# A change to a kernel

A Trainium2 kernel in raw Bass. Each change is traced through the code before it is run; then its result is given, and at the end why.

## The inputs

From the reference program:

~~~python
D_MODEL = 1024
BATCH = 1
SEQ = 128
DEPTH = 2
DEC_BATCH = 1
DEC_SEQ = 512
PAST_LEN = 256
GRID_W = 64
HEAD_DIM = 64
MIX_WIDTH = D_MODEL
GROUP_WIDTH = MIX_WIDTH // 4
GROUP_HEADS = GROUP_WIDTH // HEAD_DIM
GLA_HEADS = GROUP_HEADS
GLA_LOWRANK = 16
GLA_TAU = 16.0
GLA_CHUNK = 64
SWA_HEADS = GROUP_HEADS
SWA_KV_HEADS = 2
SWA_WINDOW = 128
SWA_BLOCK = 128
NA_HEADS = GROUP_HEADS
NA_KH = 8
NA_KW = 16
GDN_HEADS = GROUP_HEADS
GDN_CONV = 3
GDN_CHUNK = 64
D_FF = 2816
N_EXPERTS = 8
TOP_K = 2
D_FF_EXPERT = 1024
N_DENSE = (DEPTH + 1) // 2
N_MOE = DEPTH // 2
ROPE_BASE = 10000.0
CTX_BLOCK = 128
EPS = 1e-6
NEG_INF = -1e30
SWA_KV_WIDTH = SWA_KV_HEADS * HEAD_DIM
IN_SPLITS = [GROUP_WIDTH] * 4 + [GLA_LOWRANK] * 2 + [GROUP_WIDTH, SWA_KV_WIDTH, SWA_KV_WIDTH] + [GROUP_WIDTH] * 3 + [GROUP_WIDTH] * 4 + [GDN_HEADS] * 4
IN_COLS = sum(IN_SPLITS)
kernel_name = 'hybrid_parallel_heads_diffusion_step'
~~~

The reference program's inputs, by name, type and shape:

~~~text
x_prompt: float32 [1, 128, 1024]
x_sample: float32 [1, 512, 1024]
cache_swa_k: float32 [1, 2, 2, 256, 64]
cache_swa_v: float32 [1, 2, 2, 256, 64]
cache_na_k: float32 [1, 2, 4, 256, 64]
cache_na_v: float32 [1, 2, 4, 256, 64]
state_gla: float32 [1, 2, 2, 4, 64, 64]
state_gdn: float32 [1, 2, 2, 4, 64, 64]
c: float32 [1, 1024]
c_ctx: float32 [1024]
w_mod: float32 [2, 1024, 6144]
b_mod: float32 [2, 6144]
norm1_g: float32 [2, 1024]
norm2_g: float32 [2, 1024]
w_in: float32 [2, 1024, 3376]
w_out: float32 [2, 1024, 1024]
gla_wup: float32 [2, 2, 16, 256]
gla_bup: float32 [2, 2, 256]
gla_onorm: float32 [2, 64]
swa_qnorm: float32 [2, 64]
swa_knorm: float32 [2, 64]
swa_sink: float32 [2, 4]
na_qnorm: float32 [2, 64]
na_knorm: float32 [2, 64]
na_rpb: float32 [2, 4, 15, 31]
gdn_conv: float32 [2, 3, 768]
gdn_alog: float32 [2, 2, 4]
gdn_dtbias: float32 [2, 2, 4]
gdn_onorm: float32 [2, 64]
ffn_w1: float32 [1, 1024, 2816]
ffn_w3: float32 [1, 1024, 2816]
ffn_w2: float32 [1, 2816, 1024]
moe_router: float32 [1, 1024, 8]
moe_w1: float32 [1, 8, 1024, 1024]
moe_w3: float32 [1, 8, 1024, 1024]
moe_w2: float32 [1, 8, 1024, 1024]
~~~

## The kernel

This version passes the check below. Parts that the changes do not touch are left out, as marked.

~~~python
from contextlib import ExitStack
import numpy as np
import concourse.bass as bass
from concourse import mybir
F32 = mybir.dt.float32
BF16 = mybir.dt.bfloat16
F16 = mybir.dt.float16
ALU = mybir.AluOpType
ACT = mybir.ActivationFunctionType
AX = mybir.AxisListType
P = 128
D = 1024
KT = D // P
NP_TOK, NS_TOK = 128, 512
T = NP_TOK + NS_TOK
# ... lines 16 to 24 left out
WCOL = 256
SLOT = KT * WCOL
NSLOT = 4
W_SCALE = 512.0
N_MOD, N_IN, N_OUT = 6 * D // WCOL, 12, D // WCOL
DENSE_ITEMS = FF // WCOL
EXPERT_ITEMS = 4
CAP = 128
# ... lines 33 to 36 left out
V_COLS = 384
AQ, AK, AV, SMALL, AR, SQ, SK, NQ, NK, DQ, DK, DV, DR = 0, 2, 4, 6, 7, 9, 11, 12, 14, 16, 18, 20, 22
NBLK = 24
R_BETA, R_DEC = 32, (64, 96)
C_N1, C_N2, C_BMOD, C_BUP, C_AON, C_SQN, C_SKN, C_SINK, C_NQN, C_NKN, C_CONV, C_ALOG, C_DTB, C_DON, C_EPS, C_ONE, \
    C_ZERO = 0, 8, 16, 64, 68, 69, 70, 71, 75, 76, 77, 95, 96, 97, 98, 99, 100
NPAR = 101
OA, OB, OC, OD = 0, 2, 4, 6
def build(nc, A):
    with ExitStack() as ctx:
        def sb(name, shape, dt=F32):
            return ctx.enter_context(nc.sbuf_tensor(name, shape, dt))
        def sem(name):
            return ctx.enter_context(nc.semaphore(name))
        xT = sb("xT", [P, KT, T])
        hT = sb("hT", [P, KT, T])
        pj = sb("pj", [P, NBLK, T])
        vtok = sb("vtok", [P, 5, V_COLS])
# ... lines 55 to 57 left out
        ident = sb("ident", [P, P])
# ... lines 59 to 72 left out
        par = sb("par", [P, DEPTH, NPAR])
        wup = sb("wup", [32, DEPTH, 4, P])
        cT = sb("cT", [P, KT, 2])
        mod = sb("mod", [P, 48, 2])
        s1 = sb("s1", [P, 2, KT, 2])
# ... lines 78 to 81 left out
        before = sb("before", [P, P], BF16)
        tokid = sb("tokid", [P, 5], F16)
        block_expert = sb("block_expert", [P, BLOCKS], mybir.dt.int32)
        ps = ctx.enter_context(nc.psum_tensor("ps", [P, 8 * 512], F32))
        cossin = hT[:, 6:8, 0:NS_TOK]
        cE = hT[:, :, 0:2]
        wk = work[:, :, :].rearrange("p a b -> p (a b)")
# ... lines 89 to 95 left out
        def bank(n, w=512):
            return ps[:, n * 512:n * 512 + w]
        def halves(region, n):
            return region.bitcast(F16)[:, 0:n], region.bitcast(F16)[:, n:2 * n]
        def split_slot(phase, n):
            at = (wk[:, 0:SLOT], wk[:, SLOT:2 * SLOT], scr[:, 0:SLOT], scr[:, SLOT:2 * SLOT])
# ... lines 102 to 111 left out
        def slot3(n):
            return ring[:, n % NSLOT, :].rearrange("p (k c) -> p k c", k=KT)
        def slot2(n):
            return ring[:, n % NSLOT, :].rearrange("p (c n) -> p c n", c=2)
        c_loaded = sem("c_loaded")
        consts_loaded = sem("consts_loaded")
        w_loaded = [sem(f"w_loaded{i}") for i in range(NSLOT)]
        w_used = sem("w_used")
        w_loaded += [sem(f"w_loaded{i}") for i in range(NSLOT, NRING)]
# ... lines 121 to 127 stand in the diff
            rt_rank slots_ready hrow_copied hrow_stored y_scaled y_summed c_padded row_in row_exp row_scanned
            spread_ready spread_free_v spread_free_a conv_sq conv_sum conv_r ssq_out rstd_ready
            prod_ready prod_free_v prod_free_a hn_sq hn_sum hn_r w_high h_high h_low proj_done
# ... lines 131 to 134 left out
        S = {n: sem(n) for n in names}
        block = ctx.enter_context(nc.Block())
        met = {"pe": 0, "dve": 0, "act": 0}
        def meet(who, eng):
# ... lines 139 to 152 stand in the diff
            n += 3 * DENSE_ITEMS if l == 0 else 0
        def uses(n):
            return n // NSLOT + 1
# ... lines 156 to 190 left out
        def split_hi(act, phase, n, shift=0, hshift=0):
            act.wait_ge(w_loaded[n % NSLOT], shift * 16 + 16 * uses(n))
            nc.scalar.mul(split_slot(phase, n)[0], ring[:, n % NSLOT, :], W_SCALE).then_inc(S["w_high"], 1)
            n_hi["act"] += 1
        def split_lo(dve, phase, n, shift=0, hshift=0):
            n_hi["dve"] += 1
            dve.wait_ge(S["w_high"], hshift + n_hi["dve"])
            nc.vector.scalar_tensor_tensor(split_slot(phase, n)[1], ring[:, n % NSLOT, :], W_SCALE,
                                           split_slot(phase, n)[0], ALU.mult, ALU.subtract).then_inc(w_used, 1)
        def split_act(act, phase):
            hi, lo = split_h(phase)
            for a in range(0, KT, 4):
                nc.scalar.copy(hi[:, a:a + 4, :], hT[:, a:a + 4, :]).then_inc(S["h_high"], 1)
        def split_dve(dve, phase):
            hi, lo = split_h(phase)
            for a in range(0, KT, 4):
                n_h["dve"] += 1
                dve.wait_ge(S["h_high"], n_h["dve"])
                nc.vector.tensor_tensor(lo[:, a:a + 4, :], hT[:, a:a + 4, :], hi[:, a:a + 4, :], ALU.subtract)
# ... lines 210 to 214 left out
        def sigmoid(act, l, out, x, scale=1.0):
            zero, one = par[:, l, C_ZERO:C_ZERO + 1], par[:, l, C_ONE:C_ONE + 1]
            nc.scalar.activation(out, x, ACT.Exp, bias=zero, scale=-scale)
            act.drain()
# ... lines 219 to 271 stand in the diff
        def ssq(call):
            return hT[:, 7 if call == 2 else 2, :]
        def square_act(act, call, k):
            if k >= 2:
                act.wait_ge(S["sq_free"], KT * call + k - 1)
            nc.scalar.activation(sq_buf(call, k), xT[:, k, :], ACT.Square, bias=par[:, 0, C_ZERO:C_ZERO + 1],
                                 scale=1.0).then_inc(S["sq_ready"], 1)
        def square_sum_dve(dve, call, k):
            dve.wait_ge(S["sq_ready"], KT * call + k + 1)
            if k == 0:
                ins = nc.vector.tensor_copy(ssq(call), sq_buf(call, 0))
            else:
                dve.wait_ge(S["sq_free"], KT * call + k)
                ins = nc.vector.tensor_tensor(ssq(call), ssq(call), sq_buf(call, k), ALU.add)
            ins.then_inc(S["sq_free"], 1)
        def norm_pe(pe, call):
            pe.wait_ge(S["sq_free"], KT * (call + 1))
# ... lines 289 to 295 stand in the diff
            act.wait_ge(S["ssq_out"], call + 1)
            nc.scalar.activation(rstd, pair(0), ACT.Ln, bias=par[:, l, C_EPS:C_EPS + 1], scale=1.0 / D)
            act.drain()
            nc.scalar.activation(rstd, rstd, ACT.Exp, bias=par[:, l, C_ZERO:C_ZERO + 1],
# ... lines 300 to 305 stand in the diff
                                               bias=mod[:, 24 * w + k, s:s + 1], scale=1.0)
# ... lines 307 to 319 stand in the diff
                                                             ALU.mult, ALU.mult)
                    ins.then_inc(S["xs_ready"], 1)
                if k > 0 and call < 3:
                    dve.wait_ge(S["hi_ready"], KT * call + k)
                    for s, (a, b) in enumerate(STREAMS):
                        ins = nc.vector.scalar_tensor_tensor(lo[:, k - 1, a:b], hT[:, k - 1, a:b],
                                                             mod[:, 24 * w + k - 1, s:s + 1], hi[:, k - 1, a:b],
                                                             ALU.add, ALU.subtract)
                    ins.then_inc(S["hk_ready"], 1)
            for phase, n in after_it:
                split_lo(dve, phase, n)
# ... lines 331 to 334 left out
        vt = vtok[:, :, :].rearrange("p a b -> p (a b)")
# ... lines 336 to 348 left out
        def product_pe(pe, l, j):
# ... lines 350 to 352 left out
            if j < NBLK:
                n, m = base_in[l] + j // 2, slice(j % 2 * P, j % 2 * P + P)
                pe.wait_ge(w_used, n + 1)
                w = w3k(split_slot("mix", n))
                for a, b in PIECES:
                    for k in range(KT):
                        if j == 0 and a == 0:
                            pe.wait_ge(S["hk_ready"], 2 * KT * l + k + 1)
                        mm = mm3(pair(j % 2)[:, a:b], [x[:, k, m] for x in w], [x[:, k, a:b] for x in hp],
                                 k == 0, k == KT - 1)
            else:
                h, t = divmod(j - NBLK, 5)
                n, at, c1 = base_in[l] + N_IN + h, slice(t * P, t * P + P), (WCOL, V_COLS - WCOL)[h]
                pe.wait_ge(w_used, n + 1)
# ... lines 367 to 376 left out
        def decay_pe(pe, l, d):
            if d == 0:
                pe.wait_ge(S["prod_free_v"], l * HALF + 1)
            else:
                pe.wait_ge(S["decay_read"], 2 * l + 1)
# ... lines 382 to 385 left out
            mm.then_inc(S["decay_ready"], 1)
        def decay_dve(dve, l, d):
            dve.wait_ge(S["decay_ready"], 2 * l + d + 1)
# ... lines 389 to 392 left out
            dve.drain().then_inc(S["decay_read"], 1)
            z = zrows[:, 2 * d:2 * d + 2]
            nc.vector.scalar_tensor_tensor(z, decay[d], 2.0, z, ALU.mult, ALU.subtract).then_inc(S["decay_in"], 1)
        def decay_act(act, l):
            act.wait_ge(S["decay_in"], 2 * l + 2)
            nc.scalar.activation(gla_buf, gla_buf, ACT.Exp, bias=par[:, l, C_ZERO:C_ZERO + 1])
            act.drain()
            nc.scalar.activation(gla_buf, gla_buf, ACT.Ln, bias=par[:, l, C_ONE:C_ONE + 1],
                                 scale=1.0).then_inc(S["decay_ln"], 1)
        def decay_scan_dve(dve, l):
            dve.wait_ge(S["decay_ln"], l + 1)
# ... lines 404 to 462 left out
        def gla_exp_act(act, l, it):
# ... lines 464 to 466 left out
            for d in range(2):
                c = decay[d][:, :, gla_step(it, d)[2]]
                nc.scalar.activation(w4(A_E1)[:, d], c, ACT.Exp, bias=zero, scale=1.0 / 16)
                ins = nc.scalar.activation(w4(A_KI)[:, d], c, ACT.Exp, bias=zero, scale=-1.0 / 16)
            ins.then_inc(S["gla_exp"], 1)
        def gla_front_dve(dve, l, it):
# ... lines 473 to 475 left out
            for d in range(2):
                at = gla_step(it, d)[2]
# ... lines 478 to 482 left out
            for d in range(2):
                a = gla_step(it, d)[1]
                ins = nc.vector.tensor_tensor(w4(A_KE)[:, d], w4(A_KI)[:, d],
                                              gla_dl[:, 2 * d:2 * d + 2, a:a + 1].to_broadcast([P, 2, L]), ALU.mult)
            ins.then_inc(S["gla_front"], 1)
        def gla_front_pe(pe, l, it):
# ... lines 489 to 495 left out
            for d in range(2):
                at = gla_step(it, d)[2]
# ... lines 498 to 505 left out
        def gla_mask_dve(dve, l, it):
            dve.wait_ge(S["gla_pf"], 10 * l + it + 1)
            ins = nc.vector.tensor_tensor(w4(A_AM), bank(4)[:, 0:256].rearrange("p (d g c) -> p d g c", d=2, g=2),
# ... lines 509 to 531 left out
        def gla_state_dve(dve, l, it):
            dve.wait_ge(S["gla_pm"], 10 * l + it + 1)
            dve.drain()
            for d in range(2):
                s, a, at = gla_step(it, d)
# ... lines 537 to 541 left out
                ins = nc.vector.tensor_tensor(o, o, gla_oc(d)[:, 0], ALU.add)
# ... lines 543 to 548 left out
            nc.vector.tensor_tensor(vt3, s_rows, s_rows, ALU.mult).then_inc(S["front_sq"], 1)
# ... lines 550 to 555 left out
            nc.tensor.matmul(bank(7)[:, 0:b - a], blk[:, :], vt[:, a:b], start=True, stop=True).then_inc(S["front_sum"], 1)
# ... lines 557 to 586 left out
            nc.vector.tensor_tensor(tail, n_rows[:, 3], n_rows[:, 3], ALU.mult).then_inc(S["front_sq"], 1)
# ... lines 588 to 599 left out
        def n_ln_act(act, l, i):
            act.wait_ge(S["front_sum"], 6 * l + 5 + i)
            for b in range(2):
                ins = nc.scalar.activation((vrow + [tail])[2 * i + b], pair(2 + b), ACT.Ln, bias=par[:, l, C_EPS:C_EPS + 1],
# ... lines 604 to 861 left out
        PE_AT = interleave([(x,) for x in EARLY], [(x,) for x in LATE])
        DVE_AT, ACT_AT = interleave(DVE_EARLY, DVE_LATE), interleave(ACT_EARLY, ACT_LATE)
        def gdn_wait(eng, kind, l, w, name):
            at = {"gdn_mm": PE_AT, "gdn_el": DVE_AT, "gdn_cp": ACT_AT}[kind]
# ... lines 866 to 870 left out
        (G_E, G_QD, G_AT, G_LV0, G_LV1, G_X, G_XT, G_US, G_W, _, G_KB, _, G_QK, G_KE, G_N) = range(15)
# ... lines 872 to 910 left out
        def cols_pe(pe, l):
# ... lines 912 to 917 left out
            for a in range(10):
                at = slice(a * L, a * L + L)
# ... lines 920 to 945 left out
        def gdn_pe(pe, l, w, x):
            K, Q, V = ((lambda h, g, at, r=r: pj[h, r + g, at]) for r in (DK, DQ, DV))
            if x == "P":
                if w >= 2:
                    gdn_wait(pe, "gdn_el", l, w - 2, "s1")
                for d, g, m, u in gpairs():
                    at, c = gchunk(w, d, m), slice(L * u, L * u + L)
# ... lines 953 to 1050 left out
        def gdn_dve(dve, l, w, i, late):
# ... lines 1052 to 1071 left out
            elif x[0] == "U":
# ... lines 1073 to 1075 left out
                if v < 5:
                    ins = level(w, v + 1)
# ... lines 1078 to 1083 left out
                elif v == 2:
                    kb = gbuf(w, G_KB, 1024).rearrange("p (d g n k c) -> p d k g n c", d=2, g=2, n=2, k=2)
                    for d in range(2):
                        tt(kb[:, d, 0], gdir4(gbank(w, 3), d), gcols(c_beta, w, d), ALU.mult)
                        ins = tt(kb[:, d, 1], gdir4(gbank(w, 2), d), gcols(c_egb, w, d), ALU.mult)
                    ins.then_inc(S["gdn_el"], 1)
                elif v == 3:
                    for d in range(2):
                        ins = tt(gdir4(gbuf(w, G_KE), d), gdir4(gbank(w, 2), d), gcols(c_kec, w, d), ALU.mult)
                    ins.then_inc(S["gdn_el"], 1)
                elif v == 4:
                    ins.then_inc(S["gdn_el"], 1)
                else:
                    for d in range(2):
                        ins = tt(gdir(gbuf(w, G_QD), d), gdir(gbuf(w, G_QD), d), pj[:, DQ:DQ + 2, gtok(w, d)], ALU.mult)
                    ins.then_inc(S["gdn_el"], 1)
            elif x[0] == "X":
                v = int(x[1])
                gdn_wait(dve, "gdn_mm", l, w, x)
                for d in range(2):
# ... lines 1104 to 1108 left out
                    ins = tt(y, y, blocks_of(gbank(w, 1)[:, 256 + 128 * d:384 + 128 * d], v), ALU.subtract)
                ins.then_inc(S["gdn_el"], 1)
# ... lines 1111 to 1113 left out
            elif x[0] == "C":
# ... lines 1115 to 1118 left out
                for d in range(2):
# ... lines 1120 to 1125 left out
                    ins = tt(o, o, gbank(w, 3)[:, 2 * L * d:2 * L * d + 2 * L].rearrange("p (g c) -> p g c", g=2), ALU.add)
                ins.then_inc(S["gdn_el"], 1)
# ... lines 1128 to 1185 left out
        def pv_bank(i):
            return bank(6 + i % 2)
        def pair_scores_pe(pe, l, i):
# ... lines 1189 to 1194 stand in the diff
            if x["ctx"]:
                for p, h in enumerate(HALVES):
                    mm = nc.tensor.matmul(bank(2 + p)[:, 0:PAST], pj[h, x["q"], at], ck[h, x["c"], :], start=True, stop=True)
# ... lines 1198 to 1207 left out
        def pv_pe(pe, l, i):
# ... lines 1209 to 1215 left out
            for j in range(n):
                for p, h in enumerate(HALVES):
                    vc = x["vc"][p]
                    v = vtok[:, x["loc"][j], vc:vc + L] if j < len(x["loc"]) else cv[:, j - len(x["loc"]), vc:vc + L]
                    nc.tensor.matmul(pv_bank(i)[h, 0:P], v, ptbuf(2 * i + p)[:, j * P:(j + 1) * P],
                                     start=(j == 0), stop=(j == n - 1))
            pe.wait_ge(S["r_ready"], l * NPR + i + 1)
            for p, h in enumerate(HALVES):
                mm = nc.tensor.matmul(pv_bank(i)[h, 256:256 + P], att_rec(i)[:, p, :], ident[:, :], start=True, stop=True)
# ... lines 1225 to 1230 stand in the diff
                    pair_scores_pe(pe, l, i + 1)
                probs_pe(pe, l, 2 * i - 1)
                pv_pe(pe, l, i - 2)
                probs_pe(pe, l, 2 * i)
            meet("pe", pe)
        def logits_dve(dve, l, i):
# ... lines 1237 to 1241 left out
            sc = ps[:, 0:1024].rearrange("p (u c) -> p u c", u=2)[:, :, 0:nl]
            if x["t"] == 0:
                ins = nc.vector.tensor_scalar(lg[:, :, 0:nl], sc, L ** -0.5, None, ALU.mult)
            elif x["kind"] == "B":
                m0 = (x["loc"][0] - x["t"] + 1) * P
                nc.vector.scalar_tensor_tensor(lg[:, :, 0:nl], sc, L ** -0.5,
                                               swamask[:, m0:m0 + nl].unsqueeze(1).to_broadcast([P, 2, nl]), ALU.mult, ALU.add)
            else:
# ... lines 1250 to 1255 stand in the diff
            ins.then_inc(S["lg_read"], 1)
            w = n
            if x["kind"] == "B":
                c = C_SINK + x["heads"][0]
                nc.vector.tensor_copy(lg[:, :, n:n + 1], par[:, l, c:c + 3:2].unsqueeze(2))
                w = n + 1
            dve.drain()
            nc.vector.tensor_reduce(att[:, a:a + 2], lg[:, :, 0:w], AX.X, ALU.max)
# ... lines 1264 to 1269 stand in the diff
                if 1 <= i <= NPR:
                    if i >= 3:
                        dve.wait_ge(S["pv_ready"], l * NPR + i - 2)
                    dve.wait_ge(S["p_ready"], l * NU + 2 * i)
                    a = 8 + 2 * ((i - 1) % 2)
                    nc.vector.reciprocal(att_rec(i - 1),
                                         att[:, a:a + 2].unsqueeze(2).to_broadcast([P, 2, L])).then_inc(S["r_ready"], 1)
# ... lines 1277 to 1282 left out
        def attn_act(act, l):
# ... lines 1284 to 1293 left out
            def copy(u):
                if 0 <= u < NU:
# ... lines 1296 to 1299 left out
                    nc.scalar.copy(ptbuf(u)[:, 0:n], ps[:, 4 * 512:4 * 512 + n]).then_inc(S["pt_copied"], 1)
# ... lines 1301 to 1311 left out
            meet("act", act)
        def out_pe(pe, l):
            hp = split_h("mix")
            for d in range(KT):
                n = base_out[l] + d // 2
# ... lines 1317 to 1322 stand in the diff
                    for k in range(KT):
                        mm = mm3(pair(d)[:, a:b], [x[:, k, m] for x in w], [x[:, k, a:b] for x in hp],
                                 k == 0, k == KT - 1)
                mm.then_inc(S["out_ready"], 1)
        def out_act(act, l):
            split_hi(act, "mix", base_out[l])
            split_hi(act, "mix", base_out[l] + 1)
# ... lines 1330 to 1335 left out
        def residual(d, src, g):
            for s, (a, b) in enumerate(STREAMS):
                ins = nc.vector.scalar_tensor_tensor(xT[:, d, a:b], src[:, a:b], mod[:, g + d, s:s + 1],
# ... lines 1339 to 1352 left out
        vt = vtok[:, :, :].rearrange("p a b -> p (a b)")
# ... lines 1354 to 1380 left out
        def msplit(n):
            at = (wk[:, 0:SLOT], wk[:, SLOT:2 * SLOT], scr[:, 0:SLOT], scr[:, SLOT:2 * SLOT], flat[:, 0:SLOT],
# ... lines 1383 to 1393 left out
        def router_pe(pe):
# ... lines 1395 to 1401 left out
            for g in range(10):
# ... lines 1403 to 1415 left out
                mm.then_inc(S["ht_ready"], 1)
        def router_act(act):
            def copy(g):
                act.wait_ge(S["ht_ready"], g + 1)
# ... lines 1420 to 1507 left out
        def onehot_dve(dve, b):
            if b >= 1:
                dve.wait_ge(S["tab_mm"], b)
            for j in range(10):
                ins = nc.vector.tensor_scalar(onehot[:, j, :], count_up, float(CAP * b), slot_f[:, j:j + 1], ALU.add, ALU.is_equal)
# ... lines 1513 to 1537 left out
        def x_dve(dve, b):
            for g in range(2):
                dve.wait_ge(S["xg_high"], 2 * b + g + 1)
                at = slice(4 * g, 4 * g + 4)
# ... lines 1542 to 1556 left out
        def extra_act(act, b):
# ... lines 1558 to 1561 left out
            if b > 10:
                s, half = (b - 11) // 2, (b - 11) % 2
                for j in range(4):
                    ins = nc.scalar.activation(diag[:, j, :], ident[:, :], ACT.Identity, bias=par[:, 1, C_ZERO:C_ZERO + 1],
# ... lines 1566 to 1568 left out
            if b <= 10:
                dst = xtok[:, (b - 1) // 2, 512 * ((b - 1) % 2):512 * ((b - 1) % 2) + 512]
            else:
                dst = g2row[:, s, 512 * half:512 * half + 512]
# ... lines 1573 to 1655 left out
        def hid_act(act, q):
            act.wait_ge(S["t_ready"], q + 1)
            nc.scalar.copy(hid_buf(q)[0].rearrange("p c s -> p (c s)"), bank(6 + q % 2)[:, 0:256]).then_inc(S["hd_high"], 1)
        def y_act(act, b):
# ... lines 1660 to 1662 left out
            for half in range(2):
                nc.scalar.copy(y_sb[:, 512 * half:512 * half + 512], bank(half)).then_inc(S["y_free"], 1)
# ... lines 1665 to 1696 left out
        def hid_dve(dve, q):
            dve.wait_ge(S["hd_high"], q + 1)
            hi, lo = (x.rearrange("p c s -> p (c s)") for x in hid_buf(q))
            nc.vector.tensor_tensor(lo, bank(6 + q % 2)[:, 0:256], hi, ALU.subtract).then_inc(S["hd_low"], 1)
        def moe_dve(dve):
# ... lines 1702 to 1722 left out
            for t in range(5):
# ... lines 1724 to 1729 left out
                nc.vector.tensor_tensor(y, y, xtok[:, t, :], ALU.add).then_inc(S["y_summed"], 1)
        def act_buf(i):
            return w3k(halves(pj[:, 8 + 2 * (i % 2):10 + 2 * (i % 2), :].rearrange("p a b -> p (a b)"), 2 * T), 2)
        def up_pe(pe, n, q0):
            hp = split_h("ffn")
            w = [w3k(split_slot("ffn", n + i)) for i in range(2)]
            for c in range(2):
                for i in range(2):
# ... lines 1738 to 1740 left out
                    if c == 0:
                        pe.wait_ge(w_used, n + i + 1)
                    for a, e in PIECES:
                        for k in range(KT):
                            if q == 0 and a == 0:
                                pe.wait_ge(S["hk_ready"], KT + k + 1)
# ... lines 1747 to 1749 left out
        def down_pe(pe, n, item, q0):
            pe.wait_ge(w_used, n + 1)
            pe.wait_ge(S["hid_ready"], 2 * item + 2)
            w = w3k(split_slot("ffn", n), 2)
            hid = act_buf(item)
# ... lines 1755 to 1760 stand in the diff
                                 [x[:, c, a:e] for x in hid], c == 0, c == 1)
                mm.then_inc(S["f_ready"], 1)
        def up_act(act, item, q0):
            for c in range(2):
                q = q0 + 2 * c
                act.wait_ge(S["f_ready"], q + 1)
                if item > 0:
                    act.wait_ge(S["hid_ready"], 2 * item + c - 1)
                sigmoid(act, 0, pj[:, 12 + c, :], pair(q), 1.0 / W_SCALE).then_inc(S["f_exp"], 1)
        def up_dve(dve, item, q0):
            hi, lo = act_buf(item)
            for c in range(2):
                e = pj[:, 12 + c, :]
                q = q0 + 2 * c
                dve.wait_ge(S["f_exp"], 2 * item + c + 1)
                nc.vector.scalar_tensor_tensor(e, pair(q), 1.0 / W_SCALE, e, ALU.mult,
                                               ALU.mult).then_inc(S["f_free"], 1)
                dve.drain()
                dve.wait_ge(S["f_ready"], q + 2)
                nc.vector.scalar_tensor_tensor(e, pair(q + 1), 1.0 / W_SCALE, e, ALU.mult,
                                               ALU.mult).then_inc(S["f_free"], 1)
                dve.drain()
                nc.vector.tensor_copy(hi[:, c, :], e)
# ... lines 1784 to 1792 stand in the diff
            if q0 == Q_LAST:
                square_sum_dve(dve, 2, KT - 1)
            dve.drain()
        def ffn(up, down, split):
            for n in range(2, 4):
                split(n, None)
            up(0, 0, 0)
            split(4, 4)
            for i in range(DENSE_ITEMS):
                q, more = 4 + 12 * i, i + 2 < DENSE_ITEMS
                if more:
                    split(5 + 3 * i, 12 * i + 4)
                if i + 1 < DENSE_ITEMS:
                    up(i + 1, q, 2 + 3 * i)
                    if more:
                        split(6 + 3 * i, 12 * i + 8)
                        split(7 + 3 * i, 12 * i + 8)
                    else:
                        split(5 + 3 * i, 12 * i + 8)
                    down(i, q + 4, 4 + 3 * i)
                else:
                    down(i, q, 2 + 3 * i)
        def ffn_pe(pe, l):
# ... lines 1816 to 1822 stand in the diff
                if after is not None:
                    act.wait_ge(S["f_ready"], after)
                split_hi(act, "ffn", base_ffn[l] + n)
            ffn(lambda i, q, n: up_act(act, i, q), lambda *a: None, split)
# ... lines 1827 to 1829 left out
        def early_in(l):
            return [("mix", base_in[l] + n) for n in range(2)]
        def early_ffn(l):
            return [("ffn", base_ffn[l] + n) for n in range(2)] if l == 0 else []
        def moe_sp(sp):
# ... lines 1835 to 1837 left out
            sp.wait_ge(S["blocks_ready"], 1)
            sp.wait_ge(w_used, base_ffn[1])
            expert = []
            for n, x in enumerate(MSEQ):
# ... lines 1842 to 1848 left out
                elif n == NSLOT:
                    sp.wait_ge(S["ht_ready"], 10)
                src = A["e13"][bass.ds(e * 8 + (2 * i + x[2]), 1)] if x[0] == "u" else A["e2"][bass.ds(e * 4 + i, 1)]
                sp.dma_start(mring(n), src.rearrange("a p n -> p (a n)")).then_inc(w_loaded[n % NRING], 16)
            for t in range(5):
                sp.wait_ge(S["y_summed"], t + 1)
                sp.dma_start(A["y"][t * P:(t + 1) * P, :], ybuf(t, 0)).then_inc(S["out_stored"], 16)
            sp.wait_ge(S["out_stored"], 16 * 5)
        @block.sync
        def _(sp):
            def load(n, src, width=None, shift=0):
                if isinstance(shift, int) and shift == 0 and n < NSLOT:
                    pass
                else:
                    sp.wait_ge(w_used, shift + (n - NSLOT + 1))
                dst = ring[:, n % NSLOT, :] if width is None else slot3(n)[:, :, 0:width]
                sp.dma_start(dst, src).then_inc(w_loaded[n % NSLOT], 16)
# ... lines 1866 to 1885 stand in the diff
                if l == 0:
                    load(b, A["d1"][0])
                    load(b + 1, A["d3"][0])
                    b += 2
                    for i in range(DENSE_ITEMS):
                        if i + 1 < DENSE_ITEMS:
                            load(b, A["d1"][i + 1])
                            load(b + 1, A["d3"][i + 1])
                            b += 2
                        load(b, A["d2"][i])
# ... lines 1896 to 1899 left out
        def _(pool):
            for l in range(DEPTH):
                if l > 0:
                    pool.wait_ge(S["attn_done"], l)
                for dst, name in ((ck, "ck"), (cv, "cv"), (st_a[1], "sta"), (st_d[1], "std")):
                    pool.dma_start(dst[:], A[name][l]).then_inc(S["cache_in"], 16)
                pool.wait_ge(S["proj_done"], l + 1)
                pool.dma_start(cossin, A["cossin"]).then_inc(S["cache_in"], 16)
                pool.wait_ge(S["mixer_a_done"], l + 1)
                pool.dma_start(rpb.rearrange("p h m c -> p (h m c)"), A["rpb"][l]).then_inc(S["rpb_loaded"], 16)
                pool.dma_start(A["new_sta"][l], st_a[0][:]).then_inc(S["states_out"], 16)
                pool.wait_ge(S["new_kv"], l + 1)
                pool.dma_start(A["new_k"][l], pj[:, SK, 0:NP_TOK]).then_inc(S["states_out"], 16)
                pool.dma_start(A["new_nk"][l], pj[:, NK:NK + 2, 0:NP_TOK]).then_inc(S["states_out"], 16)
# ... lines 1914 to 1919 stand in the diff
        def _(pe):
# ... lines 1921 to 1932 stand in the diff
                if l == 1:
                    router_pe(pe)
# ... lines 1935 to 1938 left out
        def _(act):
            act.wait_ge(c_loaded, 32)
            nc.scalar.preload_act_table_set("natural_log_exp_and_others")
# ... lines 1942 to 1960 stand in the diff
                else:
                    ffn_act(act, l)
        @block.vector
        def _(dve):
            dve.wait_ge(c_loaded, 32)
            meet("dve", dve)
            nc.vector.tensor_scalar(cE[:], cE[:], 1.0, None, ALU.add)
            dve.drain()
            nc.vector.reciprocal(cE[:], cE[:])
            dve.drain()
# ... lines 1971 to 1982 stand in the diff
                in_dve(dve, l)
                dve.drain().then_inc(S["mixer_a_done"], 1)
                gdn_all_dve(dve, l)
                dve.drain().then_inc(S["mixer_d_done"], 1)
# ... lines 1987 to 1995 stand in the diff
                else:
                    ffn_dve(dve, l)
N_CONST = 16
def constants():
# ... lines 2000 to 2003 left out
    c = {"ident": np.eye(P), "ones": np.ones((P, P)), "blk": (j[:, None] == j[None, :]) * 1.0}
# ... lines 2005 to 2010 left out
    src = np.where(f % 32 < 16, i + 16, i - 16)
# ... lines 2012 to 2076 left out
    par = np.zeros((P, DEPTH, NPAR), f32)
# ... lines 2078 to 2111 left out
OUTS = {"y": (T, D), "new_k": (DEPTH, P, NP_TOK), "new_nk": (DEPTH, P, 2, NP_TOK), "new_v": (DEPTH, P, V_COLS),
        "new_sta": (DEPTH, P, 2, 2, L), "new_std": (DEPTH, P, 2, 2, L)}
def declare(nc, arrays):
    A = {n: nc.dram_tensor(f"in_{n}", a.shape, mybir.dt.from_np(a.dtype), kind="ExternalInput").ap()
         for n, a in arrays.items()}
    for n in BITS:
        A[n] = A[n].bitcast(BF16)
    A |= {n: nc.dram_tensor(n, s, F32, kind="ExternalOutput").ap() for n, s in OUTS.items()}
# ... lines 2120 to 2136 left out
~~~

## The check

Each version is built for the chip and then run in the instruction-level simulator with its race detector on. The run must end, and the outputs must be finite and agree with the reference within bounds. A version can fail by a data race, a semaphore race, a deadlock, NaN or inf, wrong values, a read of memory that it has not written, or a refusal by the build. The simulator fills memory that was never written with NaN and refuses most reads of bytes that still belong to an earlier tile.

## Change 1, to the kernel above

~~~diff
--- before.py
+++ after.py
@@ -121,7 +121,7 @@
         x_loaded = [sem(f"x_loaded{i}") for i in range(2)]
         y_back = [sem(f"y_back{i}") for i in range(5)]
         meeting = sem("meeting")
-        names = """front_sq front_sum front_r decay_ready decay_read decay_in decay_ln blocks_ready ht_ready
+        names = """front_sq front_sum front_r decay_ready decay_read decay_in decay_ln blocks_ready ht_ready mod_row mod_cols mod_done m1_loaded m1_used
             sq_ready sq_free xs_ready hi_ready hk_ready
             m_high m_used m_done s_ready e_ready t_ready hd_high hd_low xt_ready xg_high xg_low
             y_free y_stored oh_ready tab_mm tab_ready xk_mm xk_free diag_ready rt_logits rt_shift rt_exp rt_chosen
@@ -139,14 +139,18 @@
             met[who] += 1
             eng.drain().then_inc(meeting, 1)
             eng.wait_ge(meeting, 3 * met[who])
-        base_mod = [0, 0]
+        MGROUP = 4
         base_in, base_out, base_ffn = [0, 0], [0, 0], [0, 0]
         n = 0
+        base_late = 0
         for l in range(DEPTH):
-            base_mod[l] = n
-            n += N_MOD
+            if l == 0:
+                n += 2 * MGROUP
             base_in[l] = n
             n += N_IN + 2
+            if l == 0:
+                base_late = n
+                n += N_MOD - 2 * MGROUP
             base_out[l] = n
             n += N_OUT
             base_ffn[l] = n
@@ -219,53 +223,108 @@
             nc.scalar.activation(out, out, ACT.Ln, bias=one, scale=1.0)
             act.drain()
             return nc.scalar.activation(out, out, ACT.Exp, bias=zero, scale=-1.0)
-        MROW = 2 * N_MOD
-        PAD = MROW - 2
-        padded = wk[:, 0:KT * (MROW + PAD)].rearrange("p (k c) -> p k c", k=KT)
-        mrows = wk[0:MROW, 1024:1024 + WCOL]
-        def mod_pe(pe, l):
-            pe.wait_ge(S["c_padded"], l + 1)
-            for j in range(N_MOD):
-                pe.wait_ge(w_loaded[(base_mod[l] + j) % NSLOT], 16 * uses(base_mod[l] + j))
-                w = slot3(base_mod[l] + j)
-                for k in range(KT):
-                    mm = nc.tensor.matmul(ps[0:MROW, 0:WCOL], padded[:, k, PAD - 2 * j:PAD - 2 * j + MROW], w[:, k, :],
-                                          start=(j == 0 and k == 0), stop=(j == N_MOD - 1 and k == KT - 1))
-                mm.then_inc(w_used, 1)
-            meet("pe", pe)
-            meet("pe", pe)
-            if l == 0:
-                pe.wait_ge(consts_loaded, 16 * N_CONST)
+        N_GROUP = N_MOD // MGROUP
+        cpad = wk[:, 4800:4800 + KT * 32].rearrange("p (k c) -> p k c", k=KT)
+        vt = vtok[:, :, :].rearrange("p a b -> p (a b)")
+        pick = ident[:, :].rearrange("p (t c) -> p t c", t=4)[:, :, 0:2]
+        mod_next = vt[:, 1536:1632].rearrange("p (m s) -> p m s", s=2)
+        mflat = (pj[:, 0:8, :].rearrange("p a b -> p (a b)"), hT[:, :, :].rearrange("p a b -> p (a b)"))
+        def mrow(l, g):
+            return wk[:, 3200 + WCOL * (g - 2):3200 + WCOL * (g - 1)] if l == 0 and g >= 2 else vt[:, WCOL * g:WCOL * g + WCOL]
+        def mbuf(t):
+            return mflat[t // 2][:, SLOT * (t % 2):SLOT * (t % 2) + SLOT]
+        def pad_dve(dve):
+            nc.vector.memset(cpad, 0.0)
+            dve.drain()
+            nc.vector.tensor_copy(cpad[:, :, 0:2], cT[:, :, :])
+            dve.drain().then_inc(S["c_padded"], 1)
+        def mod_group_pe(out, srcs, used):
+            for k in range(KT):
+                for t in range(MGROUP):
+                    mm = nc.tensor.matmul(out[32 * t:32 * t + 32, :], cpad[:, k, :], srcs[t][:, k, :],
+                                          start=(k == 0), stop=(k == KT - 1))
+                    if k == KT - 1:
+                        mm.then_inc(used, 1)
+        def mod_ring_pe(pe, n, out):
+            for t in range(MGROUP):
+                pe.wait_ge(w_loaded[(n + t) % NSLOT], 16 * uses(n + t))
+            mod_group_pe(out, [slot3(n + t) for t in range(MGROUP)], w_used)
+        def mod_cols_pe(l, g, out):
             for m in range(2):
-                nc.tensor.matmul(ps[:, 512 + MROW * m:512 + MROW * (m + 1)], mrows[:, m * P:(m + 1) * P],
-                                 ident[0:MROW, 0:MROW], start=True, stop=True)
-            meet("pe", pe)
-            meet("pe", pe)
-        def mod_dve(dve, l):
-            nc.vector.memset(padded, 0.0)
-            dve.drain()
-            nc.vector.tensor_copy(padded[:, :, PAD:MROW], cT[:, :, :])
-            dve.drain().then_inc(S["c_padded"], 1)
-            meet("dve", dve)
-            nc.vector.tensor_copy(mrows, ps[0:MROW, 0:WCOL])
-            meet("dve", dve)
-            meet("dve", dve)
+                mm = nc.tensor.matmul(out[:, 8 * m:8 * m + 8].rearrange("p (t s) -> p t s", s=2),
+                                      mrow(l, g)[:, m * P:(m + 1) * P], pick, start=True, stop=True)
+            return mm
+        def mod_add_dve(l, g, dst, src):
             for m in range(2):
-                nc.vector.tensor_tensor(mod[:, m::2, :],
-                                        ps[:, 512 + MROW * m:512 + MROW * (m + 1)].rearrange("p (j s) -> p j s", s=2),
-                                        par[:, l, C_BMOD + m:C_BMOD + 48:2].unsqueeze(2).to_broadcast([P, N_MOD, 2]),
-                                        ALU.add)
-            dve.drain()
-            for g in (16, 40):
-                nc.vector.tensor_scalar(mod[:, g:g + 8, :], mod[:, g:g + 8, :], 1.0 / W_SCALE, None, ALU.mult)
-            for w, c in ((0, C_N1), (1, C_N2)):
-                nc.vector.scalar_tensor_tensor(s1[:, w], mod[:, 24 * w + 8:24 * w + 16, :], 1.0,
-                                               par[:, l, c:c + 8].unsqueeze(2).to_broadcast([P, 8, 2]),
-                                               ALU.add, ALU.mult)
-            meet("dve", dve)
-        def mod_act(act, l):
-            for _ in range(4):
-                meet("act", act)
+                ins = nc.vector.tensor_tensor(dst[:, 8 * g + m:8 * g + 8:2, :],
+                                              src[:, 8 * m:8 * m + 8].rearrange("p (t s) -> p t s", s=2),
+                                              par[:, l, C_BMOD + 8 * g + m:C_BMOD + 8 * g + 8:2].unsqueeze(2).to_broadcast([P, 4, 2]),
+                                              ALU.add)
+            return ins
+        def mod_end_dve(dve, l, groups):
+            dve.drain()
+            for g in groups:
+                m = mod[:, 8 * g:8 * g + 8, :]
+                if g in (2, 5):
+                    nc.vector.tensor_scalar(m, m, 1.0 / W_SCALE, None, ALU.mult)
+                if g in (1, 4):
+                    c = C_N1 if g == 1 else C_N2
+                    nc.vector.scalar_tensor_tensor(s1[:, g // 4], m, 1.0, par[:, l, c:c + 8].unsqueeze(2).to_broadcast([P, 8, 2]),
+                                                   ALU.add, ALU.mult)
+            dve.drain()
+        def mod_first_pe(pe):
+            pe.wait_ge(S["c_padded"], 1)
+            for g in range(2):
+                mod_ring_pe(pe, MGROUP * g, bank(2 + g)[:, 0:WCOL])
+                if g == 0:
+                    norm_pe(pe, 0)
+            for g in range(2):
+                pe.wait_ge(S["mod_row"], g + 1)
+                mod_cols_pe(0, g, bank(4)[:, 16 * g:16 * g + 16]).then_inc(S["mod_cols"], 1)
+        def mod_first_dve(dve):
+            for g in range(2):
+                dve.wait_ge(w_used, MGROUP * (g + 1))
+                nc.vector.tensor_copy(mrow(0, g), bank(2 + g)[:, 0:WCOL]).then_inc(S["mod_row"], 1)
+                if g == 0:
+                    dve.wait_ge(consts_loaded, 16 * N_CONST)
+                    for k in range(KT):
+                        square_sum_dve(dve, 0, k)
+            for g in range(2):
+                dve.wait_ge(S["mod_cols"], g + 1)
+                mod_add_dve(0, g, mod, bank(4)[:, 16 * g:16 * g + 16])
+            mod_end_dve(dve, 0, (0, 1))
+        LATE_AT = {4: 2, 7: 3, 10: 4, 13: 5}
+        def mod_late_pe(pe):
+            pe.wait_ge(S["mod_row"], N_GROUP)
+            for g in range(2, N_GROUP):
+                mm = mod_cols_pe(0, g, bank(6)[:, 16 * g:16 * g + 16])
+            mm.then_inc(S["mod_cols"], 1)
+        def mod_late_dve(dve):
+            dve.wait_ge(S["mod_cols"], 3)
+            for g in range(2, N_GROUP):
+                mod_add_dve(0, g, mod, bank(6)[:, 16 * g:16 * g + 16])
+            mod_end_dve(dve, 0, range(2, N_GROUP))
+            dve.drain().then_inc(S["mod_done"], 1)
+        def mod_next_pe(pe, item, at):
+            g = item - 1
+            if 0 <= g < N_GROUP:
+                pe.wait_ge(S["m1_loaded"], 64 * (g + 1))
+                mod_group_pe(at[:, 256:512], [mbuf(t).rearrange("p (k c) -> p k c", k=KT) for t in range(MGROUP)], S["m1_used"])
+            if item == 8:
+                pe.wait_ge(S["mod_row"], 2 * N_GROUP)
+                for g in range(N_GROUP):
+                    mod_cols_pe(1, g, at[:, 256 + 16 * g:272 + 16 * g])
+        def mod_next_dve(dve, item, at):
+            g = item - 1
+            if 0 <= g < N_GROUP:
+                nc.vector.tensor_copy(mrow(1, g), at[:, 256:512]).then_inc(S["mod_row"], 1)
+            if item == 8:
+                for g in range(N_GROUP):
+                    mod_add_dve(1, g, mod_next, at[:, 256 + 16 * g:272 + 16 * g])
+        def mod_turn_dve(dve):
+            dve.drain()
+            nc.vector.tensor_copy(mod[:, :, :], mod_next)
+            mod_end_dve(dve, 1, range(N_GROUP))
         rstd = wk[:, 2 * SLOT:2 * SLOT + T]
         def sq_buf(call, k):
             return pj[:, 14 + k % 2, :] if call == 2 else hT[:, k % 2, :]
@@ -289,7 +348,7 @@
             for a, b in PIECES:
                 mm = nc.tensor.matmul(pair(0)[:, a:b], ones[:, :], ssq(call)[:, a:b], start=True, stop=True)
             mm.then_inc(S["ssq_out"], 1)
-        def norm_act(act, call, l, before_it, after_it):
+        def norm_act(act, call, l, before_it, within_it, after_it):
             w = call % 2
             for phase, n in before_it:
                 split_hi(act, phase, n)
@@ -300,6 +359,9 @@
                                  scale=-0.5).then_inc(S["rstd_ready"], 1)
             out = hT if call == 3 else split_h("ffn" if w else "mix")[0]
             for k in range(KT):
+                if k == 4:
+                    for phase, n in within_it:
+                        split_hi(act, phase, n)
                 act.wait_ge(S["xs_ready"], KT * call + k + 1)
                 for s, (a, b) in enumerate(STREAMS):
                     ins = nc.scalar.activation(out[:, k, a:b], hT[:, k, a:b], ACT.Identity,
@@ -307,13 +369,16 @@
                 ins.then_inc(S["hi_ready"], 1)
             for phase, n in after_it:
                 split_hi(act, phase, n)
-        def norm_dve(dve, call, before_it, after_it):
+        def norm_dve(dve, call, before_it, within_it, after_it):
             w = call % 2
             for phase, n in before_it:
                 split_lo(dve, phase, n)
             dve.wait_ge(S["rstd_ready"], call + 1)
             hi, lo = split_h("ffn" if w else "mix")
             for k in range(KT + 1):
+                if k == 5:
+                    for phase, n in within_it:
+                        split_lo(dve, phase, n)
                 if k < KT:
                     for s, (a, b) in enumerate(STREAMS):
                         ins = nc.vector.scalar_tensor_tensor(hT[:, k, a:b], xT[:, k, a:b], s1[:, w, k, s:s + 1], rstd[:, a:b],
@@ -1189,6 +1254,8 @@
             x = PAIRS[i]
             if i:
                 pe.wait_ge(S["lg_read"], l * NPR + i)
+            if l == 0 and i in LATE_AT:
+                mod_ring_pe(pe, base_late + MGROUP * (LATE_AT[i] - 2), bank(2)[:, 256:512])
             at, kv = slice(x["t"] * P, x["t"] * P + P), slice(x["loc"][0] * P, (x["loc"][-1] + 1) * P)
             for p, h in enumerate(HALVES):
                 mm = nc.tensor.matmul(bank(p)[:, 0:x["nl"]], pj[h, x["q"], at], pj[h, x["k"], kv], start=True, stop=True)
@@ -1225,6 +1292,8 @@
             mm.then_inc(S["pv_ready"], 1)
         def attn_pe(pe, l):
             pe.wait_ge(S["cache_in"], 80 * (l + 1))
+            if l == 0:
+                pe.wait_ge(S["c_padded"], 2)
             pair_scores_pe(pe, l, 0)
             for i in range(NPR + 2):
                 if i + 1 < NPR:
@@ -1250,6 +1319,8 @@
                 m0, h = 7 - 2 * (x["t"] - 1), x["heads"][0]
                 bias = rpb[:, h:h + 2, m0:m0 + 8, :].rearrange("p h m c -> p h (m c)")
                 nc.vector.scalar_tensor_tensor(lg[:, :, 0:nl], sc, L ** -0.5, bias, ALU.mult, ALU.add)
+            if l == 0 and i in LATE_AT:
+                nc.vector.tensor_copy(mrow(0, LATE_AT[i]), bank(2)[:, 256:512]).then_inc(S["mod_row"], 1)
             if x["ctx"]:
                 ins = nc.vector.tensor_scalar(lg[:, :, nl:n], ps[:, 1024:2048].rearrange("p (u c) -> p u c", u=2)[:, :, 0:PAST],
                                               L ** -0.5, None, ALU.mult)
@@ -1264,6 +1335,8 @@
             dve.drain()
             nc.vector.tensor_scalar(att[:, a + 2:a + 4], att[:, a:a + 2], -1.0, None, ALU.mult).then_inc(S["lg_ready"], 1)
         def attn_dve(dve, l):
+            if l == 0:
+                pad_dve(dve)
             for i in range(NPR + 3):
                 if i < NPR:
                     logits_dve(dve, l, i)
@@ -1317,6 +1390,8 @@
                 pe.wait_ge(w_used, n + 1)
                 if d >= 4:
                     pe.wait_ge(S["out_free"], l * KT + d - 3)
+                if d == 3 and l == 0:
+                    pe.wait_ge(S["mod_done"], 1)
                 w = w3k(split_slot("mix", n))
                 m = slice(d % 2 * P, d % 2 * P + P)
                 for a, b in PIECES:
@@ -1755,6 +1830,8 @@
             for d in range(KT):
                 q = q0 + d
                 pe.wait_ge(S["f_free"], q - 3)
+                if d == 0:
+                    mod_next_pe(pe, item, bank(2 * (q % 4) + 1))
                 for a, e in PIECES:
                     for c in range(2):
                         mm = mm3(pair(q)[:, a:e], [x[:, c, d * P:(d + 1) * P] for x in w],
@@ -1784,9 +1861,11 @@
                 dve.drain()
                 nc.vector.tensor_tensor(lo[:, c, :], e, hi[:, c, :], ALU.subtract).then_inc(S["hid_ready"], 1)
         Q_LAST = 12 * DENSE_ITEMS - 8
-        def down_dve(dve, q0):
+        def down_dve(dve, item, q0):
             for d in range(KT):
                 dve.wait_ge(S["f_ready"], q0 + d + 1)
+                if d == 0:
+                    mod_next_dve(dve, item, bank(2 * (q0 % 4) + 1))
                 residual(d, pair(q0 + d), 40).then_inc(S["f_free"], 1)
                 if q0 == Q_LAST and d:
                     square_sum_dve(dve, 2, d - 1)
@@ -1816,7 +1895,7 @@
             b = base_ffn[l]
             ffn(lambda i, q, n: up_pe(pe, b + n, q), lambda i, q, n: down_pe(pe, b + n, i, q), lambda *a: None)
         def ffn_dve(dve, l):
-            ffn(lambda i, q, n: up_dve(dve, i, q), lambda i, q, n: down_dve(dve, q),
+            ffn(lambda i, q, n: up_dve(dve, i, q), lambda i, q, n: down_dve(dve, i, q),
                 lambda n, after: split_lo(dve, "ffn", base_ffn[l] + n))
         def ffn_act(act, l):
             def split(n, after):
@@ -1866,20 +1945,24 @@
             for dst, name in ((par, "par"), (cT, "cT")):
                 sp.dma_start(dst[:], A[name]).then_inc(c_loaded, 16)
             for j in range(NSLOT):
-                load(base_mod[0] + j, A["wmod"][0, j])
+                load(j, A["wmod"][0, j])
             consts = [(ident, "ident"), (ones, "ones"), (blk, "blk"), (rot, "rot"), (sel, "sel"),
                       (cmask, "cmask"), (incl, "incl"), (lvl, "lvl"), (swamask, "swamask"), (nmask, "nmask"),
                       (wup, "wup"), (rt, "router"), (tri, "tri"), (before, "before"), (tokid, "tokid"), (xT, "xT")]
             for dst, name in consts:
                 sp.dma_start(dst[:], A[name]).then_inc(consts_loaded, 16)
             for l in range(DEPTH):
-                for j in range(NSLOT if l == 0 else 0, N_MOD):
-                    load(base_mod[l] + j, A["wmod"][l, j])
+                if l == 0:
+                    for j in range(NSLOT, 2 * MGROUP):
+                        load(j, A["wmod"][0, j])
                 for j in range(N_IN):
                     load(base_in[l] + j, A["win"][l, j])
                 for j in range(2):
                     load(base_in[l] + N_IN + j, A["wv"][l, j])
                 sp.wait_ge(S["mixer_d_done"], l + 1)
+                if l == 0:
+                    for j in range(N_MOD - 2 * MGROUP):
+                        load(base_late + j, A["wmod"][0, 2 * MGROUP + j])
                 for j in range(N_OUT):
                     load(base_out[l] + j, A["wout"][l, j])
                 b = base_ffn[l]
@@ -1914,6 +1997,13 @@
                 pool.dma_start(A["new_v"][l], vtok[:, 0, :]).then_inc(S["states_out"], 16)
                 pool.wait_ge(S["mixer_d_done"], l + 1)
                 pool.dma_start(A["new_std"][l], st_d[0][:]).then_inc(S["states_out"], 16)
+                if l == 0:
+                    pool.wait_ge(S["hk_ready"], 2 * KT)
+                    for g in range(N_GROUP):
+                        if g:
+                            pool.wait_ge(S["m1_used"], MGROUP * g)
+                        for t in range(MGROUP):
+                            pool.dma_start(mbuf(t), A["wmod"][1, MGROUP * g + t]).then_inc(S["m1_loaded"], 16)
             moe_pool(pool)
             pool.wait_ge(S["states_out"], 80 * DEPTH)
         @block.tensor
@@ -1921,12 +2011,16 @@
             pe.wait_ge(c_loaded, 32)
             meet("pe", pe)
             for l in range(DEPTH):
-                mod_pe(pe, l)
-                norm_pe(pe, 2 * l)
+                if l == 0:
+                    mod_first_pe(pe)
+                else:
+                    norm_pe(pe, 2)
                 in_pe(pe, l)
                 gdn_all_pe(pe, l)
                 scan_out_pe(pe, l)
                 attn_pe(pe, l)
+                if l == 0:
+                    mod_late_pe(pe)
                 split_pe(pe)
                 out_pe(pe, l)
                 norm_pe(pe, 2 * l + 1)
@@ -1942,19 +2036,21 @@
             nc.scalar.activation(cE[:], cT[:], ACT.Exp, bias=par[:, 0, C_ZERO:C_ZERO + 1], scale=-1.0)
             meet("act", act)
             for l in range(DEPTH):
-                mod_act(act, l)
                 if l == 0:
+                    act.wait_ge(S["c_padded"], 1)
                     act.wait_ge(consts_loaded, 16 * N_CONST)
                     for k in range(KT):
                         square_act(act, 0, k)
-                norm_act(act, 2 * l, l, early_in(l)[0:1], early_in(l)[1:2])
+                    norm_act(act, 0, 0, [], early_in(0)[0:1], early_in(0)[1:2])
+                else:
+                    norm_act(act, 2, 1, early_in(1)[0:1], [], early_in(1)[1:2])
                 in_act(act, l)
                 gdn_all_act(act, l)
                 scan_out_act(act, l)
                 attn_act(act, l)
                 split_act(act, "mix")
                 out_act(act, l)
-                norm_act(act, 2 * l + 1, l, early_ffn(l)[0:1], early_ffn(l)[1:2])
+                norm_act(act, 2 * l + 1, l, early_ffn(l)[0:1], [], early_ffn(l)[1:2])
                 if l == 1:
                     router_act(act)
                     moe_act(act)
@@ -1971,12 +2067,13 @@
             nc.vector.tensor_tensor(cT[:], cT[:], cE[:], ALU.mult)
             dve.drain()
             for l in range(DEPTH):
-                mod_dve(dve, l)
                 if l == 0:
-                    dve.wait_ge(consts_loaded, 16 * N_CONST)
-                    for k in range(KT):
-                        square_sum_dve(dve, 0, k)
-                norm_dve(dve, 2 * l, early_in(l)[0:1], early_in(l)[1:2])
+                    pad_dve(dve)
+                    mod_first_dve(dve)
+                    norm_dve(dve, 0, [], early_in(0)[0:1], early_in(0)[1:2])
+                else:
+                    mod_turn_dve(dve)
+                    norm_dve(dve, 2, early_in(1)[0:1], [], early_in(1)[1:2])
                 dve.drain().then_inc(S["proj_done"], 1)
                 if l > 0:
                     dve.wait_ge(S["states_out"], 80 * l)
@@ -1987,9 +2084,11 @@
                 scan_out_dve(dve, l)
                 attn_dve(dve, l)
                 split_dve(dve, "mix")
+                if l == 0:
+                    mod_late_dve(dve)
                 out_dve(dve, l)
                 dve.wait_ge(S["states_out"], 80 * (l + 1))
-                norm_dve(dve, 2 * l + 1, early_ffn(l)[0:1], early_ffn(l)[1:2])
+                norm_dve(dve, 2 * l + 1, early_ffn(l)[0:1], [], early_ffn(l)[1:2])
                 if l == 1:
                     router_dve(dve)
                     moe_dve(dve)
~~~

### Trace

1. The hunks, in order.
- Names: adds `mod_row mod_cols mod_done m1_loaded m1_used`.
- Bases: `base_in[0]` becomes 8, with `base_late` 22.
- Modulation: `cpad` goes to `wk[:, 4800:5056]`, rows to `vt` or `wk[:, 3200:4224]`, `mod_next` to `vt[:, 1536:1632]`, and `mbuf` to `pj[:, 0:8]` and `hT`. Eight meets per layer-engine pattern go, four on each engine.
- Norm: `within_it` at k=4 (ACT) and k=5 (DVE).
- Attention: four ring groups into `bank(2)[:, 256:512]`, DVE copies, a second `pad_dve`.
- Out: `mod_done` wait at d=3.
- FFN: `mod_next_*` in the spare half of a pair's second bank.
- SP, Pool and main blocks: reordered loads and calls.

2. Ring numbering. Layer 0: 0..7 mod, 8..21 in and V, 22..37 late, 38..41 out, 42..74 dense. `base_in[1]` is 75, where it was 99; `base_in[0]` was 24. Both shifts (24 and 16) are multiples of 4, so `n % NSLOT` is unchanged for every later item. Each item still increments `w_used` once; layer 1's modulation uses `m1_used` instead, and has no ring numbers.

3. Can two engines' `w_used` increments pass each other? PE gives 1..8; DVE waits `MGROUP * (g + 1)` = 8 before `split_lo(8)` gives 9. DVE gives 22 for the last V item, on which PE waits before its V product. PE gives 23..38 in attention; DVE reads the i=13 scores, issued after the last group, before `split_lo(38)`. The two engines' increments stay ordered.

4. Start-up cycle? SP loads 0..3, then the constants, then 4..7 waiting `w_used` 1..4. PE waits `c_padded` 1, runs group 0 into bank 2, then `norm_pe(0)` waits `sq_free` 8. DVE waits `w_used` 4, copies, waits for the constants, sums squares; ACT squares after `c_padded` and the constants. PE then runs group 1 into bank 3, DVE waits 8. No circle forms. PE lost its `consts_loaded` wait, but `sq_free` 8 follows DVE's, so `ones` and `ident` are present. ACT's write of `hT[:, 0:2]` comes after `c_padded`, which follows the last read of `cE`.

5. Group arithmetic. `cpad[:, k, :]` is [128, 32] with two live columns, so a group writes rows 32t..32t+31 for t=0..3, all 128 partitions. Four interleaved accumulations share one bank. Does one `start` erase another? By the Trainium skill's PSUM page, a first matmul clears only the quadrants it writes, so quadrants 0..3 are independent. The column tiles differ while the row tile is the same. `pick` selects identity columns 32t and 32t+1, so the transpose returns (t, s) in 8 columns per m. `mod[:, 8g+m:8g+8:2]` is block 2(4g+t)+m, the old order, and bias columns match. Each scaling and `s1` update follows a drain.

6. `within_it`. ACT at k=4 does `split_hi(8)`, needing load 8, which needs `w_used` 5; PE already gave 8. DVE at k=4 waits `hi_ready` 4, which ACT gave before its split; at k=5 it waits `w_high` 1. It closes.

7. Attention bank 2. At i=4 PE first waits `lg_read` 4, so any DVE reads of banks 2 and 3 for the previous pair are over. It writes columns 256:512, then context scores at 0:256 with `start`; stale bits do not matter, since the group has finished. DVE copies after the scores. When `x["ctx"]` holds, the `lg_read` increment is on a later DVE instruction than the copy. For a pair without context it is earlier; `PAIRS` is not printed, though the indices start at 4, and banks 2 and 3 are rewritten only by a context pair. That point is left with a small doubt.

8. `mrow(0, 2..5)` spans 3200..4224, inside `wk[:, 2048:4096]` and the start of `rstd`. Who overwrites it before `mod_late_pe` reads? Out items 39 and 41 reach the second `wk` half; the part of it over these rows is written by DVE's `split_lo` in `out_dve`, after `mod_late_dve` has waited `mod_cols` 3. `rstd` is rewritten only in norm 1, later still. The mapping lines of `split_slot` and the attention scratch are left out.

9. Bank 6 in `mod_late_pe` follows the attention meet. `pair(3)` covers banks 6 and 7, and PE waits `mod_done` at d=3, after DVE's drain. d=0..2 use banks 0..5. DVE runs `mod_late_dve` before the residuals that read gate rows 16..23.

10. Layer 1 prefetch. Pool waits `hk_ready` 16, so norm 1 has finished with `hT`. `mbuf` takes flat 0..4095 of a 5120-element area: `hT` rows 0..6.4, and `pj` rows 0..6.4. `ssq(2)` is row 7 of `hT`, `act_buf` is `pj` 8..11, the exponentials 12..13, squares 14..15: disjoint. Group g is issued after `m1_used` 4g, so only one group of four is in flight and 64(g+1) means all landed, as the DMA page of the Trainium skill requires.

11. FFN banks. `pair(q)` fills 640 columns, so its second bank is free from 128 on. Item 1 has g=0: PE waits `f_free` q-3, writes 256:512 of that bank, then the pair. DVE waits `f_ready` q0+1, copies, and only then does the residual that gives `f_free`. Item 6 is g=5, bringing `mod_row` to 12; item 8 waits 12 and writes 96 columns; item 10 has none. DVE and PE use the same q0. `cpad` must survive here: FFN splits stop at 4096 and `rstd` at 4736. The `vt` rows follow DVE's `states_out` wait, so the `new_v` store has left.

12. Meets removed at layer 1: does ACT's `split_hi(75)` overwrite a slot still read? In the mix phase 75 takes index 1, which last held 73, the d2 of item 9; ACT waited `f_free` 125..132 (down(10), which follows down(9)) before splitting 75. The slot in use, 74, is index 2. `norm_pe(2)` waits `sq_free` 24, after DVE's reads of pair 0. `mod_turn_dve` drains, and ACT reads `mod` only after `xs_ready`. Meet totals stay equal, since four went from each engine.

13. Forecast: no printed line yields a fault. The riskiest access is `cpad` and the late rows in `wk` across attention, whose scratch layout is not printed; after attention the late rows are closed by DVE's wait for `mod_cols` 3. The version is expected to pass, with some doubt for those hidden extents.

Verdict before the run: it passes the check (chance of passing: 75 in 100).

### Result

The version failed with a data race.

~~~text
PsumBankConflict: PSUM bank conflict (core 0): PE WRITE(ps) and the earlier DVE READ(ps) both use PSUM bank 4, partitions 0-31, and nothing orders them: the earlier instruction is DVE instruction #17 and engine PE is only synchronized with DVE instructions through #15.
Prior Instruction I-23400 : DVE TensorTensor out=[dt.float32@mod_set+2:[[96, 128], [4, 4], [1, 2]]] in=[dt.float32@ps_set+2056:[[4096, 128], [1, 8]], dt.float32@par_set+17:[[202, 128], [2, 4], [0, 2]]] op=AluOpType.add 
Current Instruction I-2355 :  PE Matmult wait:S[mod_row]>=2 out=[dt.float32@ps_set+2064:[[4096, 128], [1, 8]]] in=[dt.float32@ident_set:[[128, 128], [32, 4], [1, 2]], dt.float32@vtok_set+256:[[1920, 128], [1, 128]]] start_tensor_calc=True stop_tensor_calc=True tile_size=(128, 128) tile_position=(0, 0) 
~~~

## Trying a fix

The message sets a PE matmul, waiting `mod_row` 2 and writing `ps` column 2064, against a DVE add reading `ps` from 2056. Bank 4 starts at 2048, so the write is `mod_cols_pe(0, 1, ...)` with m=0 and the read is `mod_add_dve(0, 0, ...)` with m=1. DVE gives `mod_row` 2 with its second row copy, before either column wait. After `mod_cols` 1, DVE may read group 0 while PE writes group 1. Disjoint columns do not help: the PSUM page of the Trainium skill guards by bank and quadrant. The added line `dve.wait_ge(S["mod_cols"], g + 1)` sets this off. A repair must finish both PE writes before the first DVE read. Waiting for 2 does so without another bank, and is what `mod_late_dve` already does in bank 6.

~~~diff
--- before.py
+++ after.py
@@ -290,6 +290,6 @@
                     for k in range(KT):
                         square_sum_dve(dve, 0, k)
+            dve.wait_ge(S["mod_cols"], 2)
             for g in range(2):
-                dve.wait_ge(S["mod_cols"], g + 1)
                 mod_add_dve(0, g, mod, bank(4)[:, 16 * g:16 * g + 16])
             mod_end_dve(dve, 0, (0, 1))
~~~

Both column groups are complete before DVE reads bank 4. No circle forms: PE's second group needs only `mod_row` 2, given before the new wait. PE's next work in `in_pe` waits `hk_ready`, which DVE gives after these reads. Counts stay the same, so the late wait for 3 holds. The remaining risk is a fault hidden by this early stop, chiefly `cpad` and the late rows in `wk` across attention scratch that is not printed. Chance of passing: 76 in 100.

The patched version passed the check.

The run confirms that one wait for `mod_cols` 2 clears the reported conflict and that no later fault follows under the check; the patched version was not run on a chip. It cures the fault. It gives up the overlap of group 0's adds with group 1's transposes, which the shared bank does not allow anyway. The forecast's "PE's next work in `in_pe` waits `hk_ready`" is partly a guess: `in_pe` is left out; the wait is printed in `product_pe`, whose call from `in_pe` is not shown. The try's "A repair must finish both PE writes before the first DVE read" is too strict: a second bank for group 1, or a PE wait for DVE's adds of group 0 before group 1's transposes, would also order or separate the accesses.

## Why change 1 failed

The rule comes from the Trainium skill's PSUM page: a TensorE write and a VectorE read of one bank and quadrant must be ordered, even at disjoint columns. In the kernel before the change, a `meet` stood on either side of DVE's adds. The skill page says overlapping accesses raise `PSUM_COLLISION` and return wrong data to the reader, so a chip is exposed when the two overlap (not run).

The trace in hindsight. No step traced which bank the column transposes in `mod_first_pe` write, or what orders them against DVE's reads. Step 1 leaves bank 4 out of its list, and step 4, which traces the start-up, stops at "PE then runs group 1 into bank 3, DVE waits 8. No circle forms." It tests for deadlock, the loaded constants and the reuse of `cE`, not for the PSUM banks of the transposes that follow. Step 5 checks `pick` and the output order but not which bank receives them, and its quadrant argument covers several PE groups, not PE against DVE.

The printed lines sufficed: on PE, `pe.wait_ge(S["mod_row"], g + 1)` covers DVE's work only through its row copies, not the adds that follow them. Step 9 looked at the late case, where one `mod_cols` increment follows all four groups; the first case increments per group.

Step 12 checked the meets removed at layer 1 for the ring, pair 0 and `mod`; no step checked layer 0's meet that kept PE away during the adds. Step 1's "Eight meets per layer-engine pattern" is muddled: four per engine per layer went, eight per engine in all. Step 13's "no printed line yields a fault" is false.

To carry over. When barriers around a PE-write, DVE-read exchange become per-group semaphores, list the PSUM bank and quadrants of each group. For each PE write and DVE read that share a bank and quadrant, check that a wait orders them one way or the other: PE's wait covers the read, or DVE's wait covers the write, as in the patch. Disjoint columns do not separate them.
